# Two-layer transformer: sink attention, forget-gate attention, and gated feed-forward blocks

A Trainium2 kernel in raw Bass, and a series of changes to it. Each change is traced through the code, then its result is given.

The kernel walks 92 units of 32 steps. Sync, scalar, vector and the tensor engine each run their own copy of that walk, and tables such as `STD`, `LAST`, `EARLY_O` and `LATE_O` say at which step each piece is issued. Weight tiles are split into a rounded part and a rest, kept in a ring of 24 slots, and multiplied on the tensor engine as three products per tile, token tile 0 before token tile 1. Attention runs in groups of eight heads: scores, maxima, exponentials, scaling, a turn of the probabilities (by DMA, or on the tensor engine for the last group of a layer), and the product with V in `o_ps`. Head outputs are split into `a_hi` and `a_lo`, which the output projection sweeps in the order of `OUT_PHASES`; all ordering between engines comes from counted semaphores.

## The inputs

The reference program's inputs, by name, type and shape:

~~~text
x: float32 [1, 256, 2048]
positions: int32 [1, 256]
norm_gains: float32 [2, 4, 2048]
swa_w_in: float32 [1, 2048, 3072]
swa_sinks: float32 [1, 32]
swa_w_out: float32 [1, 2048, 2048]
fox_w_in: float32 [1, 2048, 6176]
fox_b_f: float32 [1, 32]
fox_w_out: float32 [1, 2048, 2048]
ffn_w_gate_up: float32 [2, 2048, 11264]
ffn_w_down: float32 [2, 5632, 2048]
~~~

## The kernel

This version passes the check below. Parts that the changes do not touch are left out, as marked.

~~~python
from contextlib import ExitStack
import concourse.bass as bass
import numpy as np
from concourse import mybir
from concourse.alu_op_type import AluOpType as ALU
F32 = mybir.dt.float32
F32R = mybir.dt.float32r
I32 = mybir.dt.int32
ACT = mybir.ActivationFunctionType
AX = mybir.AxisListType
P = 128
D = 2048
SEQ = 256
NT = SEQ // P
KT = D // P
CH = 512
NC_D = D // CH
DH = 64
NH = D // DH
GH = CH // DH
NG = NH // GH
KV = 8
D_FF = 5632
FG = D_FF // CH
ROT = DH // 4
HALF = ROT // 2
EPS = 1e-6
SCALE = DH ** -0.5
THETA = 500000.0
NEG = -1.0e30
LOWEST = -3.0e38
ON_PE = 1
UT = 16
STEPS = NT * UT
RING = 24
STAGE = 8
PAIR = 2
NSTAGE = STAGE // PAIR
LOOP_UNITS = 3
LT = LOOP_UNITS * UT
SWA_UNITS = 2 + NG
FOX_UNITS = 3 * NG
U_SWA = 0
U_SWA_OUT = U_SWA + SWA_UNITS
U_FFN = [U_SWA_OUT + NC_D, 0]
U_FOX = U_FFN[0] + 3 * FG
U_FOX_OUT = U_FOX + FOX_UNITS
U_FFN[1] = U_FOX_OUT + NC_D
U_END = U_FFN[1] + 3 * FG
STD = dict(scores={6: (0, 1), 22: (2, 3)},
           maxima={6: (0, 1), 8: (2, 3), 22: (4, 5), 24: (6, 7)},
           exps={7: 0, 8: 1, 10: 2, 11: 3, 23: 4, 24: 5, 26: 6, 27: 7},
           scaled={9: 0, 13: 1, 25: 2, 29: 3}, turned={},
           pv={42: (0, 1), 60: (2, 3)}, out={43: 0, 61: 1})
LAST = dict(scores={6: (0, 1), 24: (2,), 31: (3,)},
            maxima={6: (0, 1), 8: (2, 3), 24: (4, 5), 31: (6, 7)},
            exps={7: 0, 8: 1, 10: 2, 11: 3, 25: 4, 26: 5, 32: 6, 33: 7},
            scaled={10: 0, 14: 1, 28: 2, 35: 3},
            turned={15: 0, 17: 1, 19: 2, 21: 3, 33: 4, 35: 5, 38: 6, 40: 7},
            pv={32: (0, 1), 43: (2, 3)}, out={})
FOX = dict(scores={14: (0, 1), 34: (2, 3)},
           maxima={14: (0, 1), 20: (2, 3), 34: (4, 5), 40: (6, 7)},
           exps={15: 0, 16: 1, 21: 2, 22: 3, 35: 4, 36: 5, 41: 6, 42: 7},
           scaled={19: 0, 25: 1, 39: 2, 45: 3}, turned={},
           pv={49: (0,), 60: (1,), 69: (2,), 80: (3,)}, out={61: 0, 81: 1})
FOX_LAST = dict(scores={14: (0, 1), 34: (2, 3)},
                maxima={14: (0, 1), 16: (2, 3), 34: (4, 5), 36: (6, 7)},
                exps={15: 0, 16: 1, 18: 2, 19: 3, 35: 4, 36: 5, 38: 6, 39: 7},
                scaled={17: 0, 21: 1, 37: 2, 41: 3},
                turned={22: 0, 24: 1, 26: 2, 28: 3, 46: 4, 48: 5, 50: 6, 52: 7},
                pv={43: (0, 1), 60: (2, 3)}, out={})
QK_ATTENDED = 22
HP = GH // 2
X0_STEPS = {1: (22, 24, 26, 28), 2: (25, 27, 29, 31), 3: (22, 24, 26, 28)}
X0_REST_STEPS = {1: (24, 26, 28, 30), 2: (27, 29, 31, 32), 3: (24, 26, 28, 30)}
Y_GAIN_STEPS = {2: (23, 28, 30), 4: (23, 27)}
X_STEPS = {1: (8, 11, 14, 18), 2: (9, 12, 14, 18), 3: (8, 11, 14, 18)}
X_REST_STEPS = {1: (10, 13, 16, 20), 2: (10, 13, 15, 19), 3: (10, 13, 16, 20)}
FG_STEPS = dict(split=34, gate=42, copy=44, turn=46, z=48, exp=50, log=52, cumulate=56, read=57)
HIDDEN_TURNED = {(1, 17): (0, 0), (1, 19): (0, 1), (2, 1): (1, 0), (2, 3): (1, 1)}
HIDDEN_HI = {(1, 25): 0, (2, 5): 1}
HIDDEN_LO = {(1, 23): 0, (2, 5): 1}
HIDDEN_LO_LAST = {(1, 23): 0, (2, 9): 1}
Q = 32
KEYS_TURNED = (1, 4, 7, 10)
QUERIES_TURNED = (18, 20)
P_STORED = {12: 0, 16: 1, 28: 2, 32: 3}
P_LOADED = {20: 0, 24: 1, 40: 2, 44: 3}
EARLY_O = {20: (0, 0), 22: (1, 0), 24: (2, 0), 28: (0, 1), 30: (1, 1)}
LATE_O = {0: [(2, 1)], 3: [(3, 0), (3, 1)], 14: [(4, 0), (4, 1)], 30: [(5, 0), (5, 1)],
          34: [(6, 0), (6, 1)], 44: [(7, 0), (7, 1)]}
LATE_O_FOX = {0: [(2, 1)], 4: [(3, 0), (3, 1)], 8: [(4, 0), (4, 1)], 10: [(5, 0), (5, 1)],
              14: [(6, 0), (6, 1)], 34: [(7, 0), (7, 1)]}
OUT_PHASES = ((0, 0, 0, 6), (0, 1, 0, 6), (0, 0, 6, 8), (0, 1, 6, 8), (1, 0, 0, 8), (1, 1, 0, 8),
              (0, 0, 8, 10), (0, 1, 8, 10), (1, 0, 8, 10), (1, 1, 8, 10), (0, 0, 10, 12), (0, 1, 10, 12), (1, 0, 10, 12), (1, 1, 10, 12),
              (0, 0, 12, 16), (0, 1, 12, 16), (1, 0, 12, 16), (1, 1, 12, 16))
OUT_STEPS = [(c, t, j) for c, t, first, end in OUT_PHASES for j in range(first, end)]
OUT_TILES = [(c, j) for c, t, j in OUT_STEPS if t == 0]
def step_order(s, first=False):
    if first:
        return s // 4 % 2, s // 8 * 4 + s % 4
    return s // UT, s % UT
def transposes_in_order():
    number = {}
    def use(*key):
        number[key] = len(number)
    for u in range(SWA_UNITS + 1):
        if u in (1, 3, 4, 5, 6):
            use("qk", {1: 0}.get(u, u - 1), 1)
        if u in (0, 2, 3, 4, 5):
            use("qk", u, 0)
    for c in range(NG):
        use("qk", U_FOX + 3 * c + 1, 1)
    return number
TR = transposes_in_order()
TR_LOOP = TR[("qk", U_FOX + 7, 1)] - TR[("qk", U_FOX + 4, 1)]
def build(nc, x, positions, norm_gains, swa_w_in, swa_sinks, swa_w_out,
          fox_w_in, fox_b_f, fox_w_out, ffn_w_gate_up, ffn_w_down, out):
    with ExitStack() as ctx:
        def sb(name, shape, dt=F32):
            return ctx.enter_context(nc.sbuf_tensor(name, shape, dt))
        def sem(name):
            return ctx.enter_context(nc.semaphore(name))
# ... lines 124 to 153 left out
        KB = 1024
# ... lines 155 to 157 left out
        def at(name, offset, shape, dt=F32):
            return nc.alloc_sbuf_tensor_at(name, shape, dt, offset=base + offset)
# ... lines 160 to 189 left out
        bank = [ctx.enter_context(nc.psum_tensor(f"bank{b}", [P, CH], F32)) for b in range(8)]
# ... lines 191 to 229 left out
        cum_dram = nc.dram_tensor("cum_scratch", (NH, SEQ), F32, kind="Internal").ap()
        p_dram = [nc.dram_tensor(f"p_scratch{m}", (P, 6 * P), F32, kind="Internal").ap() for m in range(HP)]
        first_dram = [nc.dram_tensor(f"first_scratch{m}", (P, 6 * P), F32, kind="Internal").ap() for m in range(HP)]
        def weights(u, i, pr):
            def cols(w, first, row=0):
                return w[row + pr * PAIR * P:row + (pr + 1) * PAIR * P, bass.ds(first, CH)].rearrange("(k p) n -> p k n", p=P)
# ... lines 236 to 260 left out
        def loads_before(pair):
            turn = pair // NSTAGE + 1
            in_halves = min(max(turn - U_SWA_OUT * UT // STAGE, 0), NC_D * UT // STAGE)
            return 16 * (turn + in_halves)
# ... lines 265 to 273 left out
        def mixer_unit(u):
            return u - U_SWA if u < U_FFN[0] else SWA_UNITS + NC_D + u - U_FOX
        def wait_stg_turned(eng, u, i, t):
            if u <= U_FOX:
                if u > 0:
                    eng.wait_ge(tr_done, TR[("qk", 5 if u == U_FOX else 0 if u == 2 else u - 1, t)] + 1)
                return
            c, part = divmod(u - U_FOX, 3)
            if part == 0 and t == 1:
                eng.wait_ge(tr_done, TR[("qk", u - 2, 1)] + 1 + TR_LOOP * i)
            else:
                eng.wait_ge(qk_turned, 2 * c + part + 2 * i)
        def tok(t):
            return slice(t * P, (t + 1) * P)
        def col(n):
            return slice(n * CH, (n + 1) * CH)
        def half(h):
            first = (NC_D - 1) * CH + h * CH // 2
            return slice(first, first + CH // 2)
        def whole_program(loop, unit):
            def looped(u, n):
                with loop(n) as i:
                    for part in range(LOOP_UNITS):
                        unit(u + part, i)
            def straight(first, last):
                for u in range(first, last):
                    unit(u, 0)
# ... lines 301 to 307 left out
        def ffn_part(u):
            for layer in range(2):
                if U_FFN[layer] <= u < U_FFN[layer] + 3 * FG:
                    return (layer, *divmod(u - U_FFN[layer], 3))
            return None
        def attended(u):
            if 3 <= u <= 6:
                return u - 3
            if U_FOX <= u < U_FOX_OUT and (u - U_FOX) % 3 == 2:
                return NG + (u - U_FOX) // 3
            return None
        def groups(u, s):
            for v, at_step in ((u - 2, s + 2 * STEPS), (u - 1, s + STEPS), (u, s)):
                G = attended(v)
                if G is not None:
                    tables = (STD, LAST) if G < NG else (FOX, FOX_LAST)
                    yield G, tables[(G + 1) % NG == 0], at_step
        def score_bank(G, h):
            m, a = divmod(h, 2)
            if G == NG - 1 and m >= 2:
                return bank[(5, 7)[a]]
            return bank[((3, 5), (4, 7))[m % 2][a]]
        def out_bank(u, t):
            if u == 1:
                return main[2 + t]
            return bank[3 + t] if out_chunk(u) == 1 else main[t]
        def turn_bank(u, t):
            return bank[4] if (u, t) == (0, 1) else pt_ps
        def columns(t, sink=False):
            first = t * (P + 1)
            return slice(first, first + (t + 1) * P + sink)
        def outputs_read(G, half):
            return 2 * (G - G // NG) + half
        def head_outputs(kp, t):
            if kp // 2 == NG - 1:
                return o_ps[:, :].rearrange("p (k m) -> p k m", k=2)[:, :, tok(t)]
            return o_t[:, 2 * kp:2 * kp + 2, tok(t)]
        def head_slot(G, m, a):
            return 2 * m + a
        def turned_by_dma(G):
            return (G + 1) % NG != 0
        def p_number(G, j):
            return GH * (G // NG) + j
        def turned_columns(G):
            return first_prob_t if G < NG else prob_t
        def holds_qk(u):
            return u in (0, 2, 3, 4, 5)
        def qk_transposed(u, s):
# ... lines 356 to 362 left out
            return found
        def qk_copied(u, s):
            late = attended(u) is not None
            return [(v, t) for v, t in qk_transposed(u, s) if t or not late] + [(v, t) for v, t in qk_transposed(u, s - 1) if not t and late]
        def is_v(u):
            return u == 1 or (U_FOX <= u < U_FOX_OUT and (u - U_FOX) % 3 == 2)
        def out_chunk(u):
            if U_SWA_OUT <= u < U_FFN[0]:
                return u - U_SWA_OUT
            if U_FOX_OUT <= u < U_FFN[1]:
                return u - U_FOX_OUT
            return None
        def turned_on_pe(g, t):
            return g == FG - 1 and t == 1
        def hidden_transposed(g, t):
            if turned_on_pe(g, t):
                return xt_ps[t][:, :].rearrange("p (k m) -> p k m", k=4)
            return h_t[:, :, tok(t)]
        def wait_transposed(eng, layer, g, i, t):
            if turned_on_pe(g, t):
                eng.wait_ge(ht_last, layer + 1)
            else:
                eng.wait_ge(ht_done, 2 * (layer * FG + g) - layer + t + 1 + 2 * i)
        def wait_swept(eng, u, i, t, n=0):
            ffn = ffn_part(u)
            if t == 1 and out_chunk(u) == 0:
                eng.wait_ge(tile_used, UT * u + 28)
            elif t == 1:
                eng.wait_ge(tile_used, UT * u + (4 * (n + 1) if ffn and ffn[2] == 2 else UT) + LT * i)
            elif ffn is None:
                eng.wait_ge(proj_done, mixer_unit(u) + 1 + LOOP_UNITS * i)
            elif ffn[2] < 2:
                eng.wait_ge((gate_done, up_done)[ffn[2]], ffn[0] * FG + ffn[1] + 1 + i)
            else:
                eng.wait_ge(down_done, NC_D * (ffn[0] * FG + ffn[1]) + n + 1 + NC_D * i)
        def x_part(b, t, q):
            k = NT * q + t if b == 0 else NC_D * t + q
            return NT * NC_D * b + k, x_ps[k % NC_D]
        def y_gain_count(b, t, q):
            k = NT * q + t if b % 2 else NC_D * t + q
            return 8 * (b - 1) + k + 1
# ... lines 404 to 411 left out
        ENDS = {U_FFN[0] - 1: 1, U_FOX - 1: 2, U_FFN[1] - 1: 3, U_END - 1: 4}
        block = ctx.enter_context(nc.Block())
        @block.sync
        def _(sp):
            def load_x(t, q):
                sp.dma_start(x_sb[:, t, col(q)], x[0, tok(t), col(q)]).then_inc(x_loaded[2 * q + t], 16)
            def store_probabilities(G, m):
                sp.wait_ge(first_turned, HP * G + m + 1)
                if G > 0:
                    sp.wait_ge(first_loaded[m % 2], 64 * (2 * (G - 1) + m // 2 + 1))
                sp.dma_start(first_dram[m], first_blocks[m % 2][:, :, :].rearrange("p b r -> p (b r)")).then_inc(first_stored[m % 2], 16)
# ... lines 423 to 457 left out
            for t in range(NT):
                for q in range(NC_D):
                    if (t, q) == (1, ON_PE):
                        continue
                    if (t, q) == (1, NC_D - 1):
                        for h in range(2):
                            sp.wait_ge(x_new, 8 * 3 + 4 * t + q + h)
                            sp.dma_start(out[0, tok(t), half(h)], x_sb[:, t, half(h)]).then_inc(stored, 16)
                        continue
                    sp.wait_ge(x_new, 8 * 3 + 4 * t + q + (0 if t and q > ON_PE else 1))
                    sp.dma_start(out[0, tok(t), col(q)], x_sb[:, t, col(q)]).then_inc(stored, 16)
            sp.wait_ge(stored, 16 * NT * NC_D)
            sp.wait_ge(pe_stored, 16)
        @block.scalar
        def _(act):
            act.dma_start(gains_in[:, :], norm_gains.rearrange("l g (k p) -> (l g k) p", p=P)).then_inc(gains_loaded, 16)
            def round_tile(u, i, j):
# ... lines 475 to 478 left out
                if n >= RING:
                    act.wait_ge(tile_used, n - RING + 1 + LT * i)
                row = gain_row(u)
                src = stage[:, n % STAGE, :]
                if row is None:
                    nc.scalar.activation(ring_hi[:, n % RING, :], src, ACT.Identity).then_inc(hi_ready, 1)
                else:
                    nc.scalar.activation(ring_hi[:, n % RING, :], src, ACT.Identity,
                                         scale=g_t[:, row * KT + j:row * KT + j + 1]).then_inc(hi_ready, 1)
            def x_heads(b, t, q):
                n, ps = x_part(b, t, q)
                act.wait_ge(xt_done, n + 1)
                nc.scalar.activation(a_hi[:, 4 * q:4 * q + 4, tok(t)],
                                     ps[:, :].rearrange("p (k m) -> p k m", k=4), ACT.Identity).then_inc(xt_hi, 1)
            def x_squares(b, t):
                act.wait_ge(xt_done, x_part(b, t, NC_D - 1)[0] + 1)
                nc.scalar.activation(y_sb[:, t, :], x_sb[:, t, :], ACT.Square, accum_out=xsq[:, t:t + 1]).then_inc(x_squared, 1)
            def chunk_squares(t, q):
                nc.scalar.activation(y_sb[:, t, col(q)], x_sb[:, t, col(q)], ACT.Square,
                                     accum_out=ssq[:, t, q:q + 1]).then_inc(x_squared, 1)
            def read_projection(u, i, t):
                wait_swept(act, u, i, t)
                n = out_chunk(u)
                if n is not None:
                    ps = out_bank(u, t)
                    nc.scalar.activation(y_sb[:, t, col(n)], ps[:, :], ACT.Identity)
                    nc.scalar.activation(ps[:, :], ps[:, :], ACT.Square,
                                         accum_out=ssq[:, t, n:n + 1]).then_inc(proj_read, 1)
                    return
                act.wait_ge(pre_rstd, (0 if u < U_FOX else 4) + t + 1)
                if is_v(u):
                    if u >= U_FOX + 3:
                        act.wait_ge(pv_done, 2 * (NG + (u - U_FOX) // 3) + 2 * i)
                    dst = v_sb[:, t, :]
                else:
                    wait_stg_turned(act, u, i, t)
                    dst = stg[:, t, :]
                src = out_bank(u, t)[:, :]
                if 0 < u < U_FOX and not is_v(u):
                    dst = dst.rearrange("p (h a d) -> p a h d", a=2, d=DH)
                    src = src.rearrange("p (a h d) -> p a h d", a=2, d=DH)
                nc.scalar.activation(dst, src, ACT.Identity, scale=pre_r[:, t:t + 1]).then_inc(proj_read, 1)
            def read_queries(u, t):
                act.wait_ge(tr_done, TR[("qk", u, t)] + 1)
                nc.scalar.activation(q_t[:, :, tok(t)], turn_bank(u, t)[:, :].rearrange("p (k m) -> p k m", k=GH // 2),
                                     ACT.Identity).then_inc(tr_read, 1)
            def exponentials(G, i, j):
                n = GH * G + j
                act.wait_ge(maxed, n + 1 + GH * i)
                sink = G < NG
                if sink:
                    act.wait_ge(sink_set, HP * G + j // 2 + 1)
                b = j % 4
                for t in range(NT):
                    cols = columns(t, sink)
                    last = nc.scalar.activation(prob[:, b, cols], prob[:, b, cols], ACT.Exp, bias=neg_mx[:, j, t:t + 1],
                                                accum_out=den[:, j, t:t + 1])
                last.then_inc(exped, 1)
            def read_probabilities(G, i, j):
                act.wait_ge(pt_done, p_number(G, j) + 1)
                nc.scalar.activation(turned_columns(G)[:, j % 4, :], pt_ps[:, 0:3 * P], ACT.Identity).then_inc(pt_read, 1)
            def read_output(G, i, g4):
                act.wait_ge(pv_done, 2 * G + g4 + 1 + 2 * i)
                first = 4 * (G % NG) + 2 * g4 + 4 * i
                nc.scalar.activation(o_t[:, bass.ds(first, 2), :], o_ps[:, :].rearrange("p (k m) -> p k m", k=2),
                                     ACT.Identity).then_inc(o_read, 1)
            def o_heads(layer, kp, t):
                G, g4 = divmod(kp, 2)
                if G == NG - 1:
                    act.wait_ge(pv_done, 2 * (NG * layer + G) + g4 + 1)
                else:
                    act.wait_ge(o_read, outputs_read(NG * layer + G, g4) + 1)
                last = (U_SWA_OUT, U_FOX_OUT)[layer] - 1
                if t == 1:
                    act.wait_ge(tile_used, UT * last + 2 * kp + 2)
                else:
                    wait_swept(act, last, 0, t)
                nc.scalar.activation(a_hi[:, 2 * kp:2 * kp + 2, tok(t)], head_outputs(kp, t), ACT.Identity).then_inc(ot_hi[t], 1)
            def forget_gate(s):
                if s == FG_STEPS["split"]:
                    act.wait_ge(fg_scaled, 1)
                    nc.scalar.activation(fg_hi, fg_raw[:, :, :], ACT.Identity).then_inc(fg_hi_made, 1)
                if s == FG_STEPS["exp"]:
                    act.wait_ge(fz_dve, 2)
                    nc.scalar.activation(fz[:, 2], fz[:, 1], ACT.Exp).then_inc(fz_act, 1)
                    act.wait_ge(fz_act, 1)
                    nc.scalar.activation(fz[:, 3], fz[:, 2], ACT.Ln, bias=1.0).then_inc(fz_act, 1)
            def unit(u, i):
                ffn = ffn_part(u)
                for s in range(STEPS):
                    if s == 0 and u > 1 and ffn_part(u - 1) is None and out_chunk(u - 1) != 0:
                        read_projection(u - 1, i, 1)
                    if u == 0 and s in (4, 10):
                        read_projection(0, i, s // 10)
                    if u + 1 in (U_SWA_OUT, U_FOX_OUT) and s in EARLY_O:
                        o_heads(0 if u < U_FOX else 1, *EARLY_O[s])
                    if ffn is None:
                        n = out_chunk(u)
                        if n in (0, 1):
                            for kp, t in (LATE_O if u < U_FOX else LATE_O_FOX).get(STEPS * n + s, ()):
                                o_heads(0 if u < U_FOX else 1, kp, t)
                            if n == 1 and s in (20, 24):
                                read_projection(u - 1, i, (s - 20) // 4)
                            if n == 1 and s == 28:
                                read_projection(u, i, 0)
                        elif u > 0 and s == (30 if u == 1 else 16):
                            read_projection(u, i, 0)
                        if U_FOX <= u <= U_FOX + 1:
                            forget_gate(s + STEPS * (u - U_FOX))
                        if u < U_FOX:
                            for v, t in qk_copied(u, s):
                                if v > 0:
                                    read_queries(v, t)
                    for G, when, at_step in groups(u, s):
                        if at_step in when["turned"]:
                            read_probabilities(G, i, when["turned"][at_step])
                        if at_step in when["exps"]:
                            exponentials(G, i, when["exps"][at_step])
                        if at_step in when["out"]:
                            read_output(G, i, when["out"][at_step])
                    if ffn:
                        layer, g, part = ffn
                        f = layer * FG + g
                        if part == 1 and s in (0, 2):
                            t = s // 2
                            wait_swept(act, u - 1, i, t)
                            act.wait_ge(pre_rstd, 2 * (2 * layer + 1) + t + 1)
                            if g > 0:
# ... lines 607 to 609 left out
                        if (part, s) in HIDDEN_HI:
                            t = HIDDEN_HI[part, s]
                            wait_transposed(act, layer, g, i, t)
                            nc.scalar.activation(h_hi[:, :, tok(t)], hidden_transposed(g, t), ACT.Identity).then_inc(ht_hi, 1)
                    if u in ENDS:
                        b = ENDS[u]
# ... lines 616 to 621 left out
                    if u - 1 in ENDS:
                        b = ENDS[u - 1]
                        if b == 2 and s == 0:
                            squares_of_y(b, 1, NC_D - 1)
                        if s in X_STEPS[b]:
                            x_heads(b, 1, X_STEPS[b].index(s))
                        if s in (14, 25):
                            x_squares(b, s // 25)
                    if s % 2 == 0 and u + 1 < U_END:
                        round_tile(u + 1, i, s // 2)
            def squares_of_y(b, t, n):
                f = (b // 2) * FG - 1
                act.wait_ge(y_added, 8 * f + 4 * t + n + 1)
                to = ssq_end[:, n:n + 1] if (b, t) == (4, 1) else ssq[:, t, n:n + 1]
                nc.scalar.activation(main[n][:, :], y_sb[:, t, col(n)], ACT.Square, accum_out=to).then_inc(y_squared, 1)
# ... lines 637 to 653 left out
            act.wait_ge(post_rstd, 8)
            nc.scalar.activation(diag[:, :], ident[:, :], ACT.Identity, scale=post_r[:, 1:2]).then_inc(diag_made, 1)
            act.wait_ge(pe_summed, 1)
            nc.scalar.activation(x_sb[:, 1, col(ON_PE)], gate_ps[1][:, :], ACT.Identity).then_inc(pe_read, 1)
            act.wait_ge(pe_read, 1)
            act.dma_start(out[0, tok(1), col(ON_PE)], x_sb[:, 1, col(ON_PE)]).then_inc(pe_stored, 16)
        @block.vector
        def _(dve):
            def rest_tile(u, i, j):
# ... lines 663 to 666 left out
                if row is None:
                    nc.vector.tensor_tensor(lo, src, hi, ALU.subtract).then_inc(lo_ready, 1)
                else:
                    nc.vector.scalar_tensor_tensor(out=lo, in0=src, scalar=g_t[:, row * KT + j:row * KT + j + 1], in1=hi,
                                                   op0=ALU.mult, op1=ALU.subtract).then_inc(lo_ready, 1)
            def x_rests(b, t, q):
                n, ps = x_part(b, t, q)
                dve.wait_ge(xt_hi, n + 1)
                hi = a_hi[:, 4 * q:4 * q + 4, tok(t)].bitcast(F32)
                nc.vector.tensor_tensor(a_lo[:, 4 * q:4 * q + 4, tok(t)], ps[:, :].rearrange("p (k m) -> p k m", k=4),
                                        hi, ALU.subtract).then_inc(xt_lo, 1)
            def x_mean(b, t):
                if b == 0:
                    dve.wait_ge(x_squared, NT * NC_D)
                    nc.vector.tensor_reduce(xsq[:, t:t + 1], ssq[:, t, :], AX.X, ALU.add).then_inc(x_sum, 1)
                    dve.wait_ge(x_sum, t + 1)
                else:
                    dve.wait_ge(x_squared, NT * NC_D + NT * (b - 1) + t + 1)
                nc.vector.tensor_scalar(pre_ms[:, t:t + 1], xsq[:, t:t + 1], 1.0 / D, EPS, ALU.mult, ALU.add).then_inc(pre_mean, 1)
# ... lines 686 to 701 left out
            def residual_sum(b, t, q):
# ... lines 703 to 705 left out
                nc.vector.scalar_tensor_tensor(out=x_sb[:, t, col(q)], in0=y_sb[:, t, col(q)], scalar=post_r[:, t:t + 1],
                                               in1=x_sb[:, t, col(q)], op0=ALU.mult, op1=ALU.add).then_inc(x_new, 1)
            def read_transposed(u, i, t):
                n = TR[("qk", u, t)]
                dve.wait_ge(tr_done, n + 1 + TR_LOOP * i)
                dst = k_t if u == 0 else q_t
                nc.vector.tensor_copy(dst[:, :, tok(t)], turn_bank(u, t)[:, :].rearrange("p (k m) -> p k m", k=GH // 2)).then_inc(tr_read, 1)
            def turn_keys(u, i, a):
                if a == 0:
# ... lines 715 to 730 left out
            def turn_probabilities(G, i, m):
# ... lines 732 to 744 left out
                nc.vector.transpose(blocks[:, :, 2 * Q:6 * Q].rearrange("p b (h t i) -> p h t b i", t=2, i=Q),
                                    pair[:, :, columns(1)].rearrange("p h (t b j) -> p h t b j", t=2, j=Q)).then_inc(turned, 1)
            def masked_max(G, i, j):
                n = GH * G + j
# ... lines 749 to 771 left out
            def normalise(G, i, m):
# ... lines 773 to 776 left out
                for a in range(2):
# ... lines 778 to 781 left out
                    last.then_inc(normed, 1)
            def o_rests(layer, kp, t):
                dve.wait_ge(ot_hi[t], 8 * layer + kp + 1)
                if kp // 2 == NG - 1 and t == 0:
                    dve.wait_ge(ot_hi[1], 8 * layer + kp + 1)
                nc.vector.tensor_tensor(a_lo[:, 2 * kp:2 * kp + 2, tok(t)], head_outputs(kp, t),
                                        a_hi[:, 2 * kp:2 * kp + 2, tok(t)].bitcast(F32), ALU.subtract).then_inc(ot_lo[t], 1)
            def forget_gate(s):
                if s == FG_STEPS["split"] - 4:
                    dve.wait_ge(fg_loaded, 16)
                    nc.vector.tensor_tensor(fg_raw[:, :, :], fg_raw[:, :, :],
                                            g_t[:, 4 * KT:5 * KT].unsqueeze(2).to_broadcast([P, KT, NH]), ALU.mult).then_inc(fg_scaled, 1)
                if s == FG_STEPS["split"]:
                    dve.wait_ge(fg_hi_made, 1)
                    nc.vector.tensor_tensor(fg_lo, fg_raw[:, :, :], fg_hi.bitcast(F32), ALU.subtract).then_inc(fg_lo_made, 1)
                if s == FG_STEPS["copy"]:
                    dve.wait_ge(fg_done, 1)
                    nc.vector.tensor_copy(z_t[:, :], gate_ps[0][0:2 * NH, 0:SEQ]).then_inc(zt_read, 1)
                if s == FG_STEPS["z"]:
                    dve.wait_ge(bf_loaded, 16)
                    dve.wait_ge(z_done, 1)
                    nc.vector.tensor_reduce(fz[:, 5], gate_ps[1][:, 0:NT * 2 * NH].rearrange("p (t c h) -> p t h c", t=NT, c=2),
                                            AX.X, ALU.add).then_inc(z_summed, 1)
                    dve.wait_ge(z_summed, 1)
                    for t in range(NT):
                        dve.wait_ge(pre_rstd, 2 * 2 + t + 1)
                        last = nc.vector.scalar_tensor_tensor(out=fz[:, 0, t, :], in0=fz[:, 5, t, :], scalar=pre_r[:, t:t + 1],
                                                              in1=b_f[:, :], op0=ALU.mult, op1=ALU.add)
                    last.then_inc(fz_dve, 1)
                    dve.wait_ge(fz_dve, 1)
                    nc.vector.scalar_tensor_tensor(out=fz[:, 1], in0=fz[:, 0], scalar=-1.0, in1=fz[:, 0],
                                                   op0=ALU.mult, op1=ALU.min).then_inc(fz_dve, 1)
                if s == FG_STEPS["log"]:
                    dve.wait_ge(fz_act, 2)
                    nc.vector.scalar_tensor_tensor(out=fz[:, 4], in0=fz[:, 0], scalar=0.0, in1=fz[:, 3],
                                                   op0=ALU.min, op1=ALU.subtract).then_inc(fz_dve, 1)
            def read_cumulated():
                dve.wait_ge(cum_done, 1)
                dve.wait_ge(z_done, 1)
                nc.vector.tensor_scalar(cum_t[:, :], gate_ps[0][0:NH, 0:SEQ], -1.0 / SCALE, None, ALU.mult).then_inc(cum_made, 1)
            def unit(u, i):
                ffn = ffn_part(u)
                for s in range(STEPS):
# ... lines 825 to 842 left out
                    if u - 1 in ENDS:
                        b = ENDS[u - 1]
                        if STEPS + s in X0_REST_STEPS[b]:
                            x_rests(b, 0, X0_REST_STEPS[b].index(STEPS + s))
                        if s == 1:
                            y_mean(b, 1)
                            y_gain(b, 1, NC_D - 1)
                        if s in (1, 2, 3, 4):
                            residual_sum(b, 1, s - 1)
                        if s in X_REST_STEPS[b]:
                            x_rests(b, 1, X_REST_STEPS[b].index(s))
                        if s in (18, 27):
                            x_mean(b, s // 27)
                    if ffn is None:
                        for v, t in qk_copied(u, s):
                            if v == 0 or v >= U_FOX:
                                read_transposed(v, i, t)
                        if u + 1 in (U_SWA_OUT, U_FOX_OUT) and s in EARLY_O:
                            o_rests(0 if u < U_FOX else 1, *EARLY_O[s])
                        if n in (0, 1):
                            for kp, t in (LATE_O if u < U_FOX else LATE_O_FOX).get(STEPS * n + s, ()):
                                o_rests(0 if u < U_FOX else 1, kp, t)
                        if U_FOX <= u < U_FOX_OUT:
                            part = (u - U_FOX) % 3
                            if part == 1 and s in KEYS_TURNED:
                                turn_keys(u - 1, i, KEYS_TURNED.index(s))
                            if part == 1 and s in QUERIES_TURNED:
                                turn_queries(u, i, QUERIES_TURNED.index(s))
                        if U_FOX <= u <= U_FOX + 1:
                            forget_gate(s + STEPS * (u - U_FOX))
                        if s + STEPS * (u - U_FOX) == FG_STEPS["read"]:
                            read_cumulated()
                    for G, when, at_step in groups(u, s):
                        for j in when["maxima"].get(at_step, ()):
                            masked_max(G, i, j)
                        if at_step in when["scaled"]:
                            normalise(G, i, when["scaled"][at_step])
                            if turned_by_dma(G):
                                turn_probabilities(G, i, when["scaled"][at_step])
                    if ffn:
                        layer, g, part = ffn
# ... lines 884 to 893 left out
                        if (part, s) in lo_steps:
                            t = lo_steps[part, s]
                            dve.wait_ge(ht_hi, 2 * f + t + 1 + 2 * i)
                            nc.vector.tensor_tensor(h_lo[:, :, tok(t)], hidden_transposed(g, t), h_hi[:, :, tok(t)].bitcast(F32),
                                                    ALU.subtract).then_inc(ht_lo, 1)
                        if part == 2 and (s % 4 == 0 and s > 0 or s == STEPS - 1):
# ... lines 900 to 994 left out
        def _(pool):
# ... lines 996 to 1016 left out
            def rstd(src, dst, t, meaned, count, done):
                pool.wait_ge(meaned, count)
                nc.gpsimd.tensor_tensor(dst[:, t:t + 1], src[:, t:t + 1], half_pow[:, :], ALU.pow).then_inc(done, 1)
            def post(b, t):
                rstd(post_ms, post_r, t, post_mean, 2 * (b - 1) + t + 1, post_rstd)
# ... lines 1022 to 1045 left out
            def load_cum(c, j):
                pool.dma_start(cum_b[:, j % 4, :], cum_dram[GH * c + j:GH * c + j + 1, :].to_broadcast([P, SEQ])).then_inc(
                    cum_loaded[j % 4], 16)
            def store_probabilities(c, m):
                pool.wait_ge(p_turned, HP * c + m + 1)
                pool.dma_start(p_dram[m], p_blocks[:, :, :].rearrange("p b r -> p (b r)")).then_inc(p_stored, 16)
# ... lines 1052 to 1078 left out
            def load_gains(b):
                layer, which = divmod(b - 1, 2)
                pool.dma_start(g_b[:, :], norm_gains[layer, 2 * which + 1, :].partition_broadcast(P)).then_inc(gb_loaded, 16)
# ... lines 1082 to 1094 left out
            for layer in range(2):
                pool.wait_ge(pv_done, 2 * NG * (layer + 1))
                load_gains(2 * layer + 1)
                for b in (2 * layer + 1, 2 * layer + 2):
                    post(b, 0)
                    if b == 2:
                        pool.wait_ge(tile_used, UT * U_FOX)
                        pool.dma_start(fg_raw[:, :, :], fox_w_in[0][:, 3 * D:3 * D + NH].rearrange("(k p) n -> p k n", p=P)).then_inc(fg_loaded, 16)
                    post(b, 1)
# ... lines 1104 to 1139 left out
        def _(pe):
            def product(dst, hi_a, lo_a, hi_w, lo_w, start, stop):
                nc.tensor.matmul(dst, hi_a, hi_w, start=start, stop=False)
                nc.tensor.matmul(dst, hi_a, lo_w, start=False, stop=False)
                return nc.tensor.matmul(dst, lo_a, hi_w, start=False, stop=stop)
# ... lines 1145 to 1155 left out
            def free_tr(n, i):
                if n >= 1:
                    pe.wait_ge(tr_read, n + TR_LOOP * i)
            def transpose_qk(u, i, t):
                if u < U_FOX:
# ... lines 1161 to 1168 left out
                for k in range(GH // 2):
                    last = nc.tensor.transpose(turn_bank(u, t)[:, k * P:(k + 1) * P], src[:, k * P:(k + 1) * P], ident[:, :])
                last.then_inc(tr_done, 1)
            def scores(G, i, m):
                n = GH * G + 2 * m
                if m == 0:
                    pe.wait_ge(tr_read, TR[("qk", qk_unit(G), 1)] + 1 + TR_LOOP * i)
                    if G >= NG:
                        pe.wait_ge(qk_turned, 2 * (G - NG) + 2 + 2 * i)
# ... lines 1178 to 1180 left out
                b = G if G < NG else m
                for lo, hi, keys in ((0, P, P), (P, SEQ, SEQ)):
                    for a in range(2):
                        rows = slice(DH * a, DH * (a + 1))
                        last = nc.tensor.matmul(score_bank(G, 2 * m + a)[:, lo:lo + keys], q_t[rows, m, lo:hi], k_t[rows, b, 0:keys], start=True, stop=True)
                        if lo:
                            last.then_inc(scored, 1)
            def transpose_p(G, i, j):
                n = GH * G + j
                pe.wait_ge(normed, n + 1 + GH * i)
                if p_number(G, j):
                    pe.wait_ge(pt_read, p_number(G, j))
                pe.wait_ge(tr_read, qk_before[G, j])
                for k in range(3):
                    last = nc.tensor.transpose(pt_ps[:, k * P:(k + 1) * P], prob[:, j % 4, k * P + (k > 0):][:, 0:P], ident[:, :])
                last.then_inc(pt_done, 1)
            def times_v(G, i, m):
# ... lines 1198 to 1200 left out
                if m == 2 and (G + 1) % NG == 0:
                    for t in range(NT):
                        pe.wait_ge(ot_lo[t], 8 * (G // NG) + 7)
                elif m % 2 == 0 and n > 0:
                    pe.wait_ge(o_read, outputs_read(G, m // 2) + 2 * i)
                for part, (lo, hi) in enumerate(((0, 2 * P), (2 * P, 3 * P))):
                    for a in range(2):
                        if part == 0 and not turned_by_dma(G):
                            pe.wait_ge(pt_read, p_number(G, 2 * m + a) + 1)
                        elif part == 0 and a == 0 and G < NG:
                            pe.wait_ge(first_loaded[m % 2], 64 * (2 * G + m // 2 + 1))
                        elif part == 0 and a == 0:
                            pe.wait_ge(p_loaded[m % 2], 64 * (2 * (G - NG) + m // 2 + 1) + 128 * i)
                        v0 = DH * (2 * G + a) if G < NG else DH * (2 * m + a)
                        dst = o_ps[DH * a:DH * (a + 1), SEQ * (m % 2) + P * part:SEQ * (m % 2 + 1)]
                        if not turned_by_dma(G):
                            p = turned_columns(G)[:, (2 * m + a) % 4, lo:hi]
                        elif part == 0:
                            p = p_f[:, m % 2, :, a:3 + 2 * a:2 + a, :].rearrange("p a t i -> p t a i")
                        else:
                            p = p_f[:, m % 2, :, 3 + 2 * a, :]
                        last = nc.tensor.matmul(dst, v_sb[:, part, v0:v0 + DH], p, start=part == 0, stop=part == 1)
                if m % 2:
                    last.then_inc(pv_done, 1)
                elif G >= NG and turned_by_dma(G):
                    last.then_inc(pv_pair, 1)
            def qk_unit(G):
                return 2 + G if G < NG else U_FOX + 3 * (G - NG) + 1
            def hidden_transposes(f, t):
                pe.wait_ge(hidden, 2 * f + t + 1)
                for k in range(4):
                    last = nc.tensor.transpose(xt_ps[t][:, k * P:(k + 1) * P], h_sb[:, t, k * P:(k + 1) * P], ident[:, :])
                last.then_inc(ht_last, 1)
            def forget_gate():
                pe.wait_ge(fg_lo_made, 1)
                for k in range(KT):
                    if k > 0:
                        nc.tensor.matmul(gate_ps[0][0:NH, 0:SEQ], fg_hi[:, k - 1, :], a_lo[:, k - 1, :], start=False, stop=False)
                    if k == KT - 1:
                        nc.tensor.matmul(gate_ps[0][0:NH, 0:SEQ], fg_hi[:, k, :], a_lo[:, k, :], start=False, stop=False)
                    last = nc.tensor.matmul(gate_ps[0][0:2 * NH, 0:SEQ], fg_hl[:, k, :, :], a_hi[:, k, :], start=k == 0, stop=k == KT - 1)
                last.then_inc(fg_done, 1)
            def transpose_gates():
                pe.wait_ge(zt_read, 1)
                for t in range(NT):
                    last = nc.tensor.transpose(gate_ps[1][:, t * 2 * NH:(t + 1) * 2 * NH], z_t[:, tok(t)], ident[0:2 * NH, 0:2 * NH])
                last.then_inc(z_done, 1)
            def cumulate():
# ... lines 1249 to 1296 left out
            def unit(u, i):
                ffn = ffn_part(u)
                down = ffn is not None and ffn[2] == 2
                for s in range(STEPS):
# ... lines 1301 to 1318 left out
                    if t == 1:
                        last.then_inc(tile_used, 1)
                    elif k == n_k - 1:
                        if ffn is None:
# ... lines 1323 to 1354 left out
            def keep_busy(n):
                for _ in range(n):
                    nc.tensor.matmul(o_ps[:, 0:P], ident[:, :], ident[:, :], start=True, stop=True)
# ... lines 1358 to 1368 left out
INPUTS = ["x", "positions", "norm_gains", "swa_w_in", "swa_sinks", "swa_w_out", "fox_w_in", "fox_b_f", "fox_w_out",
          "ffn_w_gate_up", "ffn_w_down"]
def kernel(**inputs):
# ... lines 1372 to 1375 left out
    handles = [nc.dram_tensor(name, a.shape, mybir.dt.from_np(a.dtype), kind="ExternalInput").ap() for name, a in arrays.items()]
    result = nc.dram_tensor("out", arrays["x"].shape, F32, kind="ExternalOutput").ap()
# ... lines 1378 to 1380 left out
~~~

## The check

Each version is built for the chip and then run in the instruction-level simulator with its race detector on. The run must end, and the outputs must be finite and agree with the reference within bounds. A version can fail by a data race (a PSUM bank conflict among them), a semaphore race, a deadlock, NaN or inf, wrong values, a read of memory that it has not written, or a refusal by the build. The simulator fills memory that was never written with NaN and refuses most reads of bytes that still belong to an earlier tile.

## Change 1, to the kernel above

~~~diff
--- before.py
+++ after.py
@@ -56,8 +56,8 @@
             maxima={6: (0, 1), 8: (2, 3), 24: (4, 5), 31: (6, 7)},
             exps={7: 0, 8: 1, 10: 2, 11: 3, 25: 4, 26: 5, 32: 6, 33: 7},
             scaled={10: 0, 14: 1, 28: 2, 35: 3},
-            turned={15: 0, 17: 1, 19: 2, 21: 3, 33: 4, 35: 5, 38: 6, 40: 7},
-            pv={32: (0, 1), 43: (2, 3)}, out={})
+            turned={15: 0, 17: 1, 19: 2, 21: 3, 31: 4, 33: 5, 38: 6, 40: 7},
+            pv={33: (0, 1), 45: (2, 3)}, out={})
 FOX = dict(scores={14: (0, 1), 34: (2, 3)},
            maxima={14: (0, 1), 20: (2, 3), 34: (4, 5), 40: (6, 7)},
            exps={15: 0, 16: 1, 21: 2, 22: 3, 35: 4, 36: 5, 41: 6, 42: 7},
@@ -86,12 +86,12 @@
 QUERIES_TURNED = (18, 20)
 P_STORED = {12: 0, 16: 1, 28: 2, 32: 3}
 P_LOADED = {20: 0, 24: 1, 40: 2, 44: 3}
-EARLY_O = {20: (0, 0), 22: (1, 0), 24: (2, 0), 28: (0, 1), 30: (1, 1)}
-LATE_O = {0: [(2, 1)], 3: [(3, 0), (3, 1)], 14: [(4, 0), (4, 1)], 30: [(5, 0), (5, 1)],
-          34: [(6, 0), (6, 1)], 44: [(7, 0), (7, 1)]}
-LATE_O_FOX = {0: [(2, 1)], 4: [(3, 0), (3, 1)], 8: [(4, 0), (4, 1)], 10: [(5, 0), (5, 1)],
+EARLY_O = {20: 0, 22: 1, 24: 2, 30: 3}
+LATE_O = {0: [(0, 1)], 2: [(1, 1)], 4: [(2, 1)], 5: [(3, 1)], 14: [(4, 0), (4, 1)], 30: [(5, 0), (5, 1)],
+          35: [(6, 0), (6, 1)], 46: [(7, 0), (7, 1)]}
+LATE_O_FOX = {0: [(0, 1)], 2: [(1, 1)], 4: [(2, 1)], 5: [(3, 1)], 8: [(4, 0), (4, 1)], 10: [(5, 0), (5, 1)],
               14: [(6, 0), (6, 1)], 34: [(7, 0), (7, 1)]}
-OUT_PHASES = ((0, 0, 0, 6), (0, 1, 0, 6), (0, 0, 6, 8), (0, 1, 6, 8), (1, 0, 0, 8), (1, 1, 0, 8),
+OUT_PHASES = ((0, 0, 0, 8), (0, 1, 0, 8), (1, 0, 0, 8), (1, 1, 0, 8),
               (0, 0, 8, 10), (0, 1, 8, 10), (1, 0, 8, 10), (1, 1, 8, 10), (0, 0, 10, 12), (0, 1, 10, 12), (1, 0, 10, 12), (1, 1, 10, 12),
               (0, 0, 12, 16), (0, 1, 12, 16), (1, 0, 12, 16), (1, 1, 12, 16))
 OUT_STEPS = [(c, t, j) for c, t, first, end in OUT_PHASES for j in range(first, end)]
@@ -518,10 +518,6 @@
                     dst = dst.rearrange("p (h a d) -> p a h d", a=2, d=DH)
                     src = src.rearrange("p (a h d) -> p a h d", a=2, d=DH)
                 nc.scalar.activation(dst, src, ACT.Identity, scale=pre_r[:, t:t + 1]).then_inc(proj_read, 1)
-            def read_queries(u, t):
-                act.wait_ge(tr_done, TR[("qk", u, t)] + 1)
-                nc.scalar.activation(q_t[:, :, tok(t)], turn_bank(u, t)[:, :].rearrange("p (k m) -> p k m", k=GH // 2),
-                                     ACT.Identity).then_inc(tr_read, 1)
             def exponentials(G, i, j):
                 n = GH * G + j
                 act.wait_ge(maxed, n + 1 + GH * i)
@@ -548,11 +544,7 @@
                     act.wait_ge(pv_done, 2 * (NG * layer + G) + g4 + 1)
                 else:
                     act.wait_ge(o_read, outputs_read(NG * layer + G, g4) + 1)
-                last = (U_SWA_OUT, U_FOX_OUT)[layer] - 1
-                if t == 1:
-                    act.wait_ge(tile_used, UT * last + 2 * kp + 2)
-                else:
-                    wait_swept(act, last, 0, t)
+                wait_swept(act, (U_SWA_OUT, U_FOX_OUT)[layer] - 1, 0, t)
                 nc.scalar.activation(a_hi[:, 2 * kp:2 * kp + 2, tok(t)], head_outputs(kp, t), ACT.Identity).then_inc(ot_hi[t], 1)
             def forget_gate(s):
                 if s == FG_STEPS["split"]:
@@ -571,7 +563,7 @@
                     if u == 0 and s in (4, 10):
                         read_projection(0, i, s // 10)
                     if u + 1 in (U_SWA_OUT, U_FOX_OUT) and s in EARLY_O:
-                        o_heads(0 if u < U_FOX else 1, *EARLY_O[s])
+                        o_heads(0 if u < U_FOX else 1, EARLY_O[s], 0)
                     if ffn is None:
                         n = out_chunk(u)
                         if n in (0, 1):
@@ -585,10 +577,6 @@
                             read_projection(u, i, 0)
                         if U_FOX <= u <= U_FOX + 1:
                             forget_gate(s + STEPS * (u - U_FOX))
-                        if u < U_FOX:
-                            for v, t in qk_copied(u, s):
-                                if v > 0:
-                                    read_queries(v, t)
                     for G, when, at_step in groups(u, s):
                         if at_step in when["turned"]:
                             read_probabilities(G, i, when["turned"][at_step])
@@ -855,10 +843,9 @@
                             x_mean(b, s // 27)
                     if ffn is None:
                         for v, t in qk_copied(u, s):
-                            if v == 0 or v >= U_FOX:
-                                read_transposed(v, i, t)
+                            read_transposed(v, i, t)
                         if u + 1 in (U_SWA_OUT, U_FOX_OUT) and s in EARLY_O:
-                            o_rests(0 if u < U_FOX else 1, *EARLY_O[s])
+                            o_rests(0 if u < U_FOX else 1, EARLY_O[s], 0)
                         if n in (0, 1):
                             for kp, t in (LATE_O if u < U_FOX else LATE_O_FOX).get(STEPS * n + s, ()):
                                 o_rests(0 if u < U_FOX else 1, kp, t)
~~~

The change moves query copies from scalar to vector, re-times `LAST`, `EARLY_O` and `LATE_O`, merges early `OUT_PHASES`, and makes `o_heads` wait through `wait_swept`. Two things are to be checked: whether `times_v` reads each `first_prob_t` slot before `read_probabilities` refills it for the head four later, and whether every `a_hi` and `a_lo` part is written before `OUT_PHASES` sweeps it.

Group 3 runs from unit 6 with `LAST`, and `first_prob_t` has four slots indexed `j % 4`, so heads 0 and 4 share slot 0. `read_probabilities` fills it for head 4 at step 31. Its only wait is `act.wait_ge(pt_done, p_number(G, j) + 1)`, here 5. The fifth `pt_done` comes from `transpose_p` of head 4, whose waits are `normed`, `pt_read` at 4 and `tr_read`; none of them concerns `times_v`. Head 0's slot is read by `times_v` for m = 0, which `pv` now lists at 33, two steps behind the turn of head 4.

The Trainium skill's TensorE page says that matmuls complete in program order, so a count raised by step 31's transposes covers only what stands before them. The products of step 33 stand behind. Nothing holds scalar's write to slot 0 until the tensor engine has read head 0 there.

For `a_hi` and `a_lo`, parts 0 to 3 of tile 0 are made in unit 5, and tile 1 at 0, 2, 4, 5 for sweeps at 8, 10, 12, 14. Parts 4 to 7 come at 14, 30, 35, 46 for sweeps at 32, 40, 48, 50. That place holds; `first_prob_t` is a data race.

Verdict: it fails with a data race.

Result: the version failed with a data race.

~~~text
RaceCondition: Single-core race (core 0)
WRITE(first_prob_t_59) without proper synchronization with prior op READ(first_prob_t_59) which is PE instruction #890, but this WRITE is only synchronized with PE instructions through #883.
Prior Instruction I-9375 :  PE Matmult wait:S[pt_read]>=1 out=[dt.float32@bank2_set:[[512, 64], [1, 256]]] in=[dt.float32@first_prob_t_59_set:[[1536, 128], [1, 256]], dt.float32@v_sb_51_set+384:[[1024, 128], [1, 64]]] start_tensor_calc=True stop_tensor_calc=False tile_size=(128, 64) tile_position=(0, 0) 
Current Instruction I-2241 : ACT Activation wait:S[pt_done]>=5 out=[dt.float32@first_prob_t_59_set:[[1536, 128], [1, 384]]] in=[dt.float32@bank6_set:[[512, 128], [1, 384]], 0, 1, 0] func=ActivationFunctionType.Identity  update:S[pt_read]++1
~~~

## Change 2, to the kernel above

~~~diff
--- before.py
+++ after.py
@@ -57,7 +57,7 @@
             exps={7: 0, 8: 1, 10: 2, 11: 3, 25: 4, 26: 5, 32: 6, 33: 7},
             scaled={10: 0, 14: 1, 28: 2, 35: 3},
             turned={15: 0, 17: 1, 19: 2, 21: 3, 33: 4, 35: 5, 38: 6, 40: 7},
-            pv={32: (0, 1), 43: (2, 3)}, out={})
+            pv={31: (0, 1), 45: (2, 3)}, out={})
 FOX = dict(scores={14: (0, 1), 34: (2, 3)},
            maxima={14: (0, 1), 20: (2, 3), 34: (4, 5), 40: (6, 7)},
            exps={15: 0, 16: 1, 21: 2, 22: 3, 35: 4, 36: 5, 41: 6, 42: 7},
@@ -86,12 +86,12 @@
 QUERIES_TURNED = (18, 20)
 P_STORED = {12: 0, 16: 1, 28: 2, 32: 3}
 P_LOADED = {20: 0, 24: 1, 40: 2, 44: 3}
-EARLY_O = {20: (0, 0), 22: (1, 0), 24: (2, 0), 28: (0, 1), 30: (1, 1)}
-LATE_O = {0: [(2, 1)], 3: [(3, 0), (3, 1)], 14: [(4, 0), (4, 1)], 30: [(5, 0), (5, 1)],
-          34: [(6, 0), (6, 1)], 44: [(7, 0), (7, 1)]}
-LATE_O_FOX = {0: [(2, 1)], 4: [(3, 0), (3, 1)], 8: [(4, 0), (4, 1)], 10: [(5, 0), (5, 1)],
+EARLY_O = {20: 0, 22: 1, 24: 2, 30: 3}
+LATE_O = {0: [(0, 1)], 2: [(1, 1)], 4: [(2, 1)], 5: [(3, 1)], 14: [(4, 0), (4, 1)], 30: [(5, 0), (5, 1)],
+          33: [(6, 0), (6, 1)], 46: [(7, 0), (7, 1)]}
+LATE_O_FOX = {0: [(0, 1)], 2: [(1, 1)], 4: [(2, 1)], 5: [(3, 1)], 8: [(4, 0), (4, 1)], 10: [(5, 0), (5, 1)],
               14: [(6, 0), (6, 1)], 34: [(7, 0), (7, 1)]}
-OUT_PHASES = ((0, 0, 0, 6), (0, 1, 0, 6), (0, 0, 6, 8), (0, 1, 6, 8), (1, 0, 0, 8), (1, 1, 0, 8),
+OUT_PHASES = ((0, 0, 0, 8), (0, 1, 0, 8), (1, 0, 0, 8), (1, 1, 0, 8),
               (0, 0, 8, 10), (0, 1, 8, 10), (1, 0, 8, 10), (1, 1, 8, 10), (0, 0, 10, 12), (0, 1, 10, 12), (1, 0, 10, 12), (1, 1, 10, 12),
               (0, 0, 12, 16), (0, 1, 12, 16), (1, 0, 12, 16), (1, 1, 12, 16))
 OUT_STEPS = [(c, t, j) for c, t, first, end in OUT_PHASES for j in range(first, end)]
@@ -518,10 +518,6 @@
                     dst = dst.rearrange("p (h a d) -> p a h d", a=2, d=DH)
                     src = src.rearrange("p (a h d) -> p a h d", a=2, d=DH)
                 nc.scalar.activation(dst, src, ACT.Identity, scale=pre_r[:, t:t + 1]).then_inc(proj_read, 1)
-            def read_queries(u, t):
-                act.wait_ge(tr_done, TR[("qk", u, t)] + 1)
-                nc.scalar.activation(q_t[:, :, tok(t)], turn_bank(u, t)[:, :].rearrange("p (k m) -> p k m", k=GH // 2),
-                                     ACT.Identity).then_inc(tr_read, 1)
             def exponentials(G, i, j):
                 n = GH * G + j
                 act.wait_ge(maxed, n + 1 + GH * i)
@@ -548,11 +544,7 @@
                     act.wait_ge(pv_done, 2 * (NG * layer + G) + g4 + 1)
                 else:
                     act.wait_ge(o_read, outputs_read(NG * layer + G, g4) + 1)
-                last = (U_SWA_OUT, U_FOX_OUT)[layer] - 1
-                if t == 1:
-                    act.wait_ge(tile_used, UT * last + 2 * kp + 2)
-                else:
-                    wait_swept(act, last, 0, t)
+                wait_swept(act, (U_SWA_OUT, U_FOX_OUT)[layer] - 1, 0, t)
                 nc.scalar.activation(a_hi[:, 2 * kp:2 * kp + 2, tok(t)], head_outputs(kp, t), ACT.Identity).then_inc(ot_hi[t], 1)
             def forget_gate(s):
                 if s == FG_STEPS["split"]:
@@ -571,7 +563,7 @@
                     if u == 0 and s in (4, 10):
                         read_projection(0, i, s // 10)
                     if u + 1 in (U_SWA_OUT, U_FOX_OUT) and s in EARLY_O:
-                        o_heads(0 if u < U_FOX else 1, *EARLY_O[s])
+                        o_heads(0 if u < U_FOX else 1, EARLY_O[s], 0)
                     if ffn is None:
                         n = out_chunk(u)
                         if n in (0, 1):
@@ -585,10 +577,6 @@
                             read_projection(u, i, 0)
                         if U_FOX <= u <= U_FOX + 1:
                             forget_gate(s + STEPS * (u - U_FOX))
-                        if u < U_FOX:
-                            for v, t in qk_copied(u, s):
-                                if v > 0:
-                                    read_queries(v, t)
                     for G, when, at_step in groups(u, s):
                         if at_step in when["turned"]:
                             read_probabilities(G, i, when["turned"][at_step])
@@ -855,10 +843,9 @@
                             x_mean(b, s // 27)
                     if ffn is None:
                         for v, t in qk_copied(u, s):
-                            if v == 0 or v >= U_FOX:
-                                read_transposed(v, i, t)
+                            read_transposed(v, i, t)
                         if u + 1 in (U_SWA_OUT, U_FOX_OUT) and s in EARLY_O:
-                            o_rests(0 if u < U_FOX else 1, *EARLY_O[s])
+                            o_rests(0 if u < U_FOX else 1, EARLY_O[s], 0)
                         if n in (0, 1):
                             for kp, t in (LATE_O if u < U_FOX else LATE_O_FOX).get(STEPS * n + s, ()):
                                 o_rests(0 if u < U_FOX else 1, kp, t)
~~~

The change moves query copies from scalar to vector, shifts the `pv` steps of `LAST`, regroups `EARLY_O`, `LATE_O` and `OUT_PHASES`, and makes `o_heads` wait through `wait_swept`. Two things are to be checked: whether the `o_heads` and `o_rests` steps feed the `OUT_PHASES` order without a circular wait, and whether `read_transposed` on vector overwrites `q_t` only after the previous group's `scores` have read it.

`o_heads` for parts 0 to 3 needs `o_read` at 1 to 4. Scalar issues those `read_output` calls in unit 4 at steps 11 and 29 and in unit 5 at 11 and 29, and `EARLY_O` uses them in unit 5 at 20, 22, 24 and 30. Parts 4 and 5 are read at unit 6 steps 11 and 29 and used at 14 and 30. Part 6 waits for `pv_done` 7 from `pv` step 31 and stands at 33; the products at 45 need `ot_lo` 7 from it, and part 7 follows at 46. `OUT_PHASES` sweeps tile 1's parts 0 to 3 at 8, 10, 12, 14, made at 0, 2, 4, 5, and parts 4 to 7 from 32, 40, 48 and 50. Every one of these waits points to an earlier step, and `o_rests` waits for the `o_heads` of its own step.

`read_transposed` waits for `tr_done` at `n + 1`, the same count that the deleted `read_queries` awaited, 5 for `("qk", 3, 0)`; the tensor engine's order of `scores` and transposes is untouched. Tile 1 of unit 3 is turned in unit 4, behind group 0's `scores` at steps 6 and 22 of unit 3. All ten first-layer `tr_read` increments now come from one in-order queue, and `scores` awaits 4, 6, 8 and 10.

Verdict: it passes the check.

Result: the version passed the check.

## Change 3, on top of change 2

~~~diff
--- before.py
+++ after.py
@@ -56,8 +56,8 @@
             maxima={6: (0, 1), 8: (2, 3), 24: (4, 5), 31: (6, 7)},
             exps={7: 0, 8: 1, 10: 2, 11: 3, 25: 4, 26: 5, 32: 6, 33: 7},
             scaled={10: 0, 14: 1, 28: 2, 35: 3},
-            turned={15: 0, 17: 1, 19: 2, 21: 3, 33: 4, 35: 5, 38: 6, 40: 7},
-            pv={31: (0, 1), 45: (2, 3)}, out={})
+            turned={15: 0, 17: 1, 19: 2, 21: 3, 31: 4, 33: 5, 38: 6, 40: 7},
+            pv={33: (0, 1), 45: (2, 3)}, out={})
 FOX = dict(scores={14: (0, 1), 34: (2, 3)},
            maxima={14: (0, 1), 20: (2, 3), 34: (4, 5), 40: (6, 7)},
            exps={15: 0, 16: 1, 21: 2, 22: 3, 35: 4, 36: 5, 41: 6, 42: 7},
@@ -86,9 +86,9 @@
 QUERIES_TURNED = (18, 20)
 P_STORED = {12: 0, 16: 1, 28: 2, 32: 3}
 P_LOADED = {20: 0, 24: 1, 40: 2, 44: 3}
-EARLY_O = {20: 0, 22: 1, 24: 2, 30: 3}
+EARLY_O = {20 + 2 * kp: kp for kp in range(4)}
 LATE_O = {0: [(0, 1)], 2: [(1, 1)], 4: [(2, 1)], 5: [(3, 1)], 14: [(4, 0), (4, 1)], 30: [(5, 0), (5, 1)],
-          33: [(6, 0), (6, 1)], 46: [(7, 0), (7, 1)]}
+          35: [(6, 0), (6, 1)], 46: [(7, 0), (7, 1)]}
 LATE_O_FOX = {0: [(0, 1)], 2: [(1, 1)], 4: [(2, 1)], 5: [(3, 1)], 8: [(4, 0), (4, 1)], 10: [(5, 0), (5, 1)],
               14: [(6, 0), (6, 1)], 34: [(7, 0), (7, 1)]}
 OUT_PHASES = ((0, 0, 0, 8), (0, 1, 0, 8), (1, 0, 0, 8), (1, 1, 0, 8),
~~~

The change moves two `turned` steps of `LAST` earlier and its first `pv` step later, spaces `EARLY_O` two steps apart, and moves one `LATE_O` entry. Two things are to be checked: whether scalar issues the `read_output` behind each `o_read` count before the `o_heads` that waits for it, and whether `times_v` reads each `first_prob_t` slot before `read_probabilities` refills it.

`EARLY_O` now lists 20, 22, 24 and 26, so `o_heads(0, 3, 0)` stands at step 26 of unit 5. For `kp` 3, `divmod` gives group 1, half 1, and the wait is `o_read` at `outputs_read(1, 1) + 1` = 4. Increments of `o_read` come only from `read_output`, also on scalar. Group 0 gives two in unit 4, at steps 11 and 29 (43 and 61 less 32). Group 1, attended in unit 4, gives the third at unit 5 step 11 and the fourth at step 29.

The Trainium skill's PSUM page calls the scalar queue strict FIFO. At step 26 the count is 3, the queue waits for 4, and the instruction that adds the fourth sits three steps behind on that same queue. Vector's `o_rests` for part 3 then waits for `ot_hi[0]` at 4, which never comes.

In `first_prob_t`, head 4 is turned at 31 into slot 0, while `pv` reads head 0's slot at 33, and `read_probabilities` waits only for `pt_done`. That is a second fault, but it lies in unit 6, which scalar never reaches. The program deadlocks in unit 5.

Verdict: it deadlocks.

Result: the version deadlocked.

~~~text
DeadlockException: Deadlock detected!
simulate(): machine quiescent with 14 timeline(s) still parked — deadlock:
  Core 0: ACT waits for an instruction of its own.
  The program has branches, so an instruction said to be still to come may never run.
  Core 0: ACT is stuck at I-2117 (EventSemaphore, just before kernel.py:548): o_read (Sem143) is 3 and must be >= 4. ACT I-2133 (Activation, kernel.py:539) would add 1, but comes 11 instructions after this wait, on the same engine; 6 more instructions would add to it.
  Core 0: DVE is stuck at I-5018 (TensorTensor, kernel.py:775): ot_hi0 (
~~~

## Change 4, on top of change 2

~~~diff
--- before.py
+++ after.py
@@ -1201,7 +1201,7 @@
                         v0 = DH * (2 * G + a) if G < NG else DH * (2 * m + a)
                         dst = o_ps[DH * a:DH * (a + 1), SEQ * (m % 2) + P * part:SEQ * (m % 2 + 1)]
                         if not turned_by_dma(G):
-                            p = turned_columns(G)[:, (2 * m + a) % 4, lo:hi]
+                            p = prob_t[:, (2 * m + a) % 4, lo:hi]
                         elif part == 0:
                             p = p_f[:, m % 2, :, a:3 + 2 * a:2 + a, :].rearrange("p a t i -> p t a i")
                         else:
@@ -1209,7 +1209,7 @@
                         last = nc.tensor.matmul(dst, v_sb[:, part, v0:v0 + DH], p, start=part == 0, stop=part == 1)
                 if m % 2:
                     last.then_inc(pv_done, 1)
-                elif G >= NG and turned_by_dma(G):
+                elif turned_by_dma(G):
                     last.then_inc(pv_pair, 1)
             def qk_unit(G):
                 return 2 + G if G < NG else U_FOX + 3 * (G - NG) + 1
~~~

The change makes `times_v` read `prob_t` for every group turned on the tensor engine, and increments `pv_pair` for every DMA-turned group of both layers. Two things are to be checked: whether `prob_t` holds what `read_probabilities` wrote through `turned_columns` for group `NG - 1`, and whether every wait on `pv_pair` still counts the pair it protects once first-layer groups increment it.

Group 3 is the first group for which `turned_by_dma` is false. Its `read_probabilities` stores into `turned_columns(G)[:, j % 4, :]`, and `turned_columns` returns `first_prob_t` for `G < NG`, that is, for group 3. `prob_t` is returned only from group 4 on, and the only such group turned on the tensor engine is group 7, attended in unit 54. In `times_v`, m = 0 of group 3 comes at `pv` step 31 of unit 6. It waits for `pt_read` at 1, which counts a store into `first_prob_t`, and then reads `prob_t[:, 0, lo:hi]`. No store has reached `prob_t` by then; the semaphore vouches for a different tensor, so the product takes bytes that were never written as `prob_t`.

`pv_pair` is now raised at m = 0 and m = 2 of groups 0, 1 and 2 as well, six increments that did not exist before. The second layer therefore starts at 6 instead of 0, and its count no longer names the pair just read. That loosens any wait on `pv_pair`, none of which is printed; before the change such a wait could be met only in unit 45 or later. The read of `prob_t` in unit 6 is met first and is refused.

Verdict: it reads memory that it has not written, or goes out of bounds.

Result: the version read memory that it had not written, or went out of bounds.

~~~text
RuntimeError: Attempt to read data for sbuf tensor prob_t_55 (id: 43) accessed memory that's potentially conflicting with
  - p_f_57 (line 159, 
~~~
